# A change to a kernel

A Trainium2 kernel in raw Bass. Each change is traced through the code before it is run; then its result is given, and at the end why.

## The inputs

From the reference program:

~~~python
D_MODEL = 1024
BATCH = 1
SEQ = 512
DEPTH = 2
DEC_BATCH = 8
DEC_SEQ = 8
PAST_LEN = 1024
PAGE_SIZE = 128
HEAD_DIM = 64
N_HEADS_FOX = D_MODEL // (2 * HEAD_DIM)
N_HEADS_DIFF = D_MODEL // (4 * HEAD_DIM)
DIFF_VDIM = 2 * HEAD_DIM
FOX_WIDTH = N_HEADS_FOX * HEAD_DIM
DIFF_QK_WIDTH = N_HEADS_DIFF * 2 * HEAD_DIM
DIFF_V_WIDTH = N_HEADS_DIFF * DIFF_VDIM
L0_KV_WIDTH = FOX_WIDTH + DIFF_QK_WIDTH
N_HEADS_DSA = D_MODEL // HEAD_DIM
N_KV_DSA = N_HEADS_DSA // 4
IDX_HEADS = 4
IDX_DIM = 64
TOPK_MAX = 256
D_FF = ((8 * D_MODEL + 3 * 256 - 1) // (3 * 256)) * 256
ROPE_THETA = 10000.0
Q_BLOCK = 128
LAMBDA_INIT = 0.8 - 0.6 * math.exp(-0.3 * 0)
FORGET_BIAS_CENTER = 2.0
EPS = 1e-6
L0_WIDTHS = (FOX_WIDTH, FOX_WIDTH, FOX_WIDTH, N_HEADS_FOX, DIFF_QK_WIDTH, DIFF_QK_WIDTH, DIFF_V_WIDTH)
L1_WIDTHS = (N_HEADS_DSA * HEAD_DIM, N_KV_DSA * HEAD_DIM, N_KV_DSA * HEAD_DIM, IDX_HEADS * IDX_DIM, IDX_DIM, IDX_HEADS)
kernel_name = 'hybrid_fox_diff_dsa_step'
~~~

The reference program's inputs, by name, type and shape:

~~~text
x_prompt: float32 [1, 512, 1024]
x_sample: float32 [8, 8, 1024]
cache_l0_k: float32 [80, 128, 1024]
cache_l0_v: float32 [80, 128, 1024]
cache_l0_logf: float32 [80, 128, 8]
cache_l1_k: float32 [80, 128, 4, 64]
cache_l1_v: float32 [80, 128, 4, 64]
cache_l1_kidx: float32 [80, 128, 64]
page_table: int32 [8, 8]
attn_norm0: float32 [1024]
w_in0: float32 [1024, 3080]
b_f0: float32 [8]
qn_fox0: float32 [64]
kn_fox0: float32 [64]
qn_diff0: float32 [64]
kn_diff0: float32 [64]
lam_q1_0: float32 [64]
lam_k1_0: float32 [64]
lam_q2_0: float32 [64]
lam_k2_0: float32 [64]
subln0: float32 [128]
w_out0: float32 [1024, 1024]
ffn_norm0: float32 [1024]
w_gate0: float32 [1024, 2816]
w_up0: float32 [1024, 2816]
w_down0: float32 [2816, 1024]
attn_norm1: float32 [1024]
w_in1: float32 [1024, 1860]
qn_dsa1: float32 [64]
kn_dsa1: float32 [64]
w_out1: float32 [1024, 1024]
ffn_norm1: float32 [1024]
w_gate1: float32 [1024, 2816]
w_up1: float32 [1024, 2816]
w_down1: float32 [2816, 1024]
~~~

## The kernel

This version passes the check below. Parts that the changes do not touch are left out, as marked.

~~~python
from contextlib import ExitStack
import math
import numpy as np
import concourse.bass as bass
from concourse import mybir
P = 128
D_MODEL, SEQ, DEC_BATCH, DEC_SEQ = 1024, 512, 8, 8
PAST_LEN, PAGE_SIZE, HEAD_DIM = 1024, 128, 64
N_PAGES = PAST_LEN // PAGE_SIZE
SAMP = DEC_BATCH * DEC_SEQ
TOK = SEQ + SAMP
PT = SEQ // P
NT = PT + 1
KC = D_MODEL // P
# ... lines 15 to 19 left out
HEADS = 16
KVH = 4
IDXH = 4
KEYS = PAST_LEN + DEC_SEQ
BANK = 512
# ... lines 25 to 36 left out
ds = bass.ds
def rows_of(t):
    return P if t < PT else SAMP
def bc(ap, axis, n):
    shape = list(ap.shape)
    shape.insert(axis, n)
    return ap.unsqueeze(axis).to_broadcast(shape)
def constant_table():
    cols, at = [], {}
    def put(name, a):
        a = np.asarray(a, np.float32)
        full = np.zeros((P, a.shape[1]), np.float32)
        full[:a.shape[0]] = a
        at[name] = (sum(c.shape[1] for c in cols), a.shape[1])
# ... lines 51 to 62 left out
    put("page_tri", (s[:, None] // N_PAGES == s[None, :] // N_PAGES) & (s[:, None] < s[None, :]))
# ... lines 64 to 70 left out
    pos = np.concatenate([np.arange(SEQ), np.tile(PAST_LEN + np.arange(DEC_SEQ), DEC_BATCH), np.zeros(SAMP)])
# ... lines 72 to 80 left out
class Steps:
    def __init__(self, eng, sem, before=0):
        self.eng, self.sem, self.before, self.n = eng, sem, before, 0
    def ok(self, ins):
        self.n += 1
        return ins.then_inc(self.sem, 1)
    def wait(self):
        self.eng.wait_ge(self.sem, self.before + self.n)
class Kernel:
    pass
class Weights:
    SIZE = 4 * BANK
    def __init__(self, K, sem):
        self.K, self.tiles, self.issued, self.counts, self.landed = K, [], 0, [0, 0], []
# ... lines 95 to 138 left out
def gate_up_tile(wg, wu, c0):
    def parts(slot):
        view = slot.rearrange("p (a k n) -> p a k n", a=2, k=KC)
        return [(view[:, a], w[:, c0:c0 + P].rearrange("(k p) n -> p k n", p=P)) for a, w in enumerate((wg, wu))]
    return parts
def load_inputs(nc, K):
    dma, small = K.sem("tokens_landed"), K.sem("small_landed")
    with nc.Block() as block:
# ... lines 147 to 154 left out
        def _(act):
            pairs = [(K.head_gain[:, i, :], g.partition_broadcast(P)) for i, g in enumerate(K.head_gains)]
            pairs += [(K.subln_row[:, :], K.subln0.partition_broadcast(P)),
                      (K.bias_f[:, :], K.b_f0.partition_broadcast(P)),
                      (K.pages[:, :], K.page_table.rearrange("(a b) n -> a (b n)", a=1)),
                      (K.page_rows[:, :], K.page_table.rearrange("b (n a) -> (b n) a", a=1)),
                      (K.subln_col[:, :], K.subln0.rearrange("(p a) -> p a", a=1))]
            pairs += [(K.lams[:, i, :], g.partition_broadcast(P)) for i, g in enumerate(K.lam_vecs)]
            with nc.allow_non_contiguous_dma(reason="gains by feature: 16 KB once"):
                for i, g in enumerate(K.norm_gains):
# ... lines 165 to 174 left out
def norm_to_features(nc, K, gain, tag):
    squared, mean_ok, rstd_ok, scaled = (K.sem(f"{tag}_{x}") for x in ("squared", "mean_ok", "rstd_ok", "scaled"))
    turned, out_act, out_dve = (K.sem(f"{tag}_{x}") for x in ("turned", "out_act", "out_dve"))
    with ExitStack() as mem:
        sb = lambda name, shape: mem.enter_context(nc.sbuf_tensor(f"{tag}_{name}", shape, F32))
# ... lines 180 to 184 left out
        def out_of_psum(eng):
            for t in range(NT):
                n = rows_of(t)
                yield t
                for half in range(2):
# ... lines 190 to 193 left out
                    for j in range(4):
# ... lines 195 to 201 left out
                        else:
                            ins = eng.activation(hi, src, ACT.Copy, scale=g)
# ... lines 204 to 262 left out
def project(nc, K, parts, tag):
    names = ("multiplied", "squared", "mean_ok", "rstd_ok", "gained", "psum_free", "roped", "turned",
             "turned_out", "copied", "chain", "copies_stored", "passed")
    S = {n: K.sem(f"{tag}_{n}") for n in names}
# ... lines 267 to 296 left out
    for i, p in enumerate(parts):
# ... lines 298 to 307 left out
    with ExitStack() as mem:
        sb = lambda name, shape: mem.enter_context(nc.sbuf_tensor(f"{tag}_{name}", shape, F32))
        square = sb("square", [P, 2, BANK])
        ms = sb("ms", [P, 2, 8])
        rstd = sb("rstd", [P, 2, 8])
        xn = sb("xn", [P, 2, BANK])
        straight = sb("straight", [P, BANK])
        crossed = sb("crossed", [P, BANK])
        res = sb("res", [P, 3, BANK])
# ... lines 317 to 326 left out
        def _(pe):
            def turn(it):
# ... lines 329 to 331 left out
                for j, (src, _, _) in enumerate(it.p.turns):
# ... lines 333 to 337 left out
            for b, p in enumerate(parts):
                block_items = info[b * NT:(b + 1) * NT]
                for a, (tile, chunks) in enumerate(p.tiles):
# ... lines 341 to 344 left out
                    for t, it in enumerate(block_items):
# ... lines 346 to 348 left out
                        for k, c in enumerate(chunks):
# ... lines 350 to 363 left out
        def _(act):
            def turn_out(it):
# ... lines 366 to 368 left out
                for j, (_, dst, scale) in enumerate(todo):
                    src = K.ps[:, 6 + it.head % 2, j * P:j * P + n]
                    ins = act.activation(dst(it.t), src, ACT.Copy, scale=scale)
# ... lines 372 to 391 left out
            for i, it in enumerate(info):
# ... lines 393 to 427 left out
        def _(dve):
            s = Steps(dve, S["chain"])
            for i, it in enumerate(info):
# ... lines 431 to 447 left out
                if p.copies:
                    for k, (sl, dst, _, _, how) in enumerate(p.copies):
# ... lines 450 to 495 left out
                elif not p.heads:
                    dve.wait_ge(S["copied"], it.copy + 1)
                    dve.sem_inc(S["psum_free"], 1)
def forget_sums(nc, K):
    S = {n: K.sem("sums_" + n) for n in ("chain", "scanned", "summed", "out", "scratch", "broadcast", "lam_sum", "lam_exp")}
    S["pages_in"] = nc.alloc_semaphore(name="sums_pages_in")
    with ExitStack() as mem:
        sb = lambda name, shape: mem.enter_context(nc.sbuf_tensor("sums_" + name, shape, F32))
# ... lines 504 to 535 left out
        def _(dve):
            s = Steps(dve, S["chain"])
# ... lines 538 to 570 left out
        def _(sp):
# ... lines 572 to 576 left out
            for b in range(DEC_BATCH):
                dst = scr[b, :, 0:PAST_LEN].rearrange("h (j k) -> j h k", j=N_PAGES)
                sp.dma_start(dst, page_cum[b * N_PAGES:(b + 1) * N_PAGES, :, :]).then_inc(S["scratch"], 16)
            sp.wait_ge(S["out"], 3)
            sp.dma_start(scr[:, :, PAST_LEN:KEYS].rearrange("b h t -> h b t"),
                         new_row[:, :].rearrange("h (b t) -> h b t", b=DEC_BATCH)).then_inc(S["scratch"], 16)
            sp.wait_ge(S["scratch"], 16 * (2 + DEC_BATCH))
            sp.wait_ge(S["broadcast"], 16)
def prompt_attention(nc, K, tag, q_at, k_at, v_at, bias_at, diag, out_at, second):
    names = ("scored", "shifted", "exped", "turned", "turned_out", "weighed", "out", "chain")
    S = {n: K.sem(f"{tag}_{n}") for n in names}
    units = [(h, qt) for h in range(HEADS) for qt in range(PT)]
    n = len(units)
    with ExitStack() as mem:
        sb = lambda name, shape: mem.enter_context(nc.sbuf_tensor(f"{tag}_{name}", shape, F32))
        scores = sb("scores", [P, 3, SEQ])
        probs = sb("probs", [P, 3, SEQ])
        probs_t = sb("probs_t", [P, 3, SEQ])
        top, minus, total, scale, scale2 = (sb(x, [P, n]) for x in ("top", "minus", "total", "scale", "scale2"))
        block = mem.enter_context(nc.Block())
        @block.tensor
        def _(pe):
            for u in range(n + 3):
                if u < n:
                    h, qt = units[u]
# ... lines 602 to 604 left out
                    pe.matmul(K.ps[:, u % 3, 0:w], q_at(h, qt), k_at(h)[:, 0:w], start=True, stop=True)\
                      .then_inc(S["scored"], 1)
                if 2 <= u < n + 2:
# ... lines 608 to 611 left out
                    for j in range(units[v][1] + 1):
# ... lines 613 to 615 left out
                if u >= 3:
                    v = u - 3
                    h, qt = units[v]
# ... lines 619 to 621 left out
                    for j in range(qt + 1):
                        val = v_at(h, j)
                        ins = pe.matmul(K.ps[:, 6 + v % 2, 0:val.shape[1]], probs_t[:, v % 3, j * P:(j + 1) * P], val,
                                        start=(j == 0), stop=(j == qt))
                    ins.then_inc(S["weighed"], 1)
        @block.scalar
        def _(act):
            for u in range(n + 2):
                if u < n:
                    h, qt = units[u]
# ... lines 632 to 635 left out
                    src = scores[:, u % 3, 0:w] if bias_at(h, qt) is not None else K.ps[:, u % 3, 0:w]
                    act.activation(probs[:, u % 3, 0:w], src, ACT.Exp, bias=minus[:, u:u + 1],
                                   accum_out=total[:, u:u + 1]).then_inc(S["exped"], 1)
                if u >= 2:
                    v = u - 2
                    w = (units[v][1] + 1) * P
                    act.wait_ge(S["turned"], v + 1)
                    if v >= 3:
                        act.wait_ge(S["weighed"], v - 2)
                    act.activation(probs_t[:, v % 3, 0:w], K.ps[:, 3 + v % 3, 0:w], ACT.Copy).then_inc(S["turned_out"], 1)
        @block.vector
        def _(dve):
            s = Steps(dve, S["chain"])
            for u in range(n + 3):
                if u < n:
                    h, qt = units[u]
                    w = (qt + 1) * P
                    ps = K.ps[:, u % 3, 0:w]
                    dve.wait_ge(S["scored"], u + 1)
# ... lines 655 to 657 left out
                    bias = bias_at(h, qt)
                    if bias is not None:
                        if u >= 3:
                            dve.wait_ge(S["exped"], u - 2)
                        s.ok(dve.tensor_tensor_reduce(scores[:, u % 3, 0:w], ps, bias, 1.0, -3e38, ALU.add, ALU.max,
# ... lines 663 to 668 left out
                if u >= 3:
                    v = u - 3
                    h, qt = units[v]
                    dve.wait_ge(S["exped"], v + 1)
                    s.ok(dve.reciprocal(scale[:, v:v + 1], total[:, v:v + 1]))
                    s.wait()
                    dst = out_at(h, qt)
                    acc = K.ps[:, 6 + v % 2, 0:dst.shape[1]]
                    if second(h):
                        s.ok(dve.tensor_scalar(scale2[:, v:v + 1], scale[:, v:v + 1], K.minus_lam[:, 0:1], None,
                                               ALU.mult))
                        s.wait()
                        dve.wait_ge(S["weighed"], v + 1)
# ... lines 682 to 684 left out
                    else:
                        dve.wait_ge(S["weighed"], v + 1)
                        dve.tensor_scalar(dst, acc, scale[:, v:v + 1], None, ALU.mult).then_inc(S["out"], 1)
def turn_attention(nc, K, att, tag, subln):
    S = {n: K.sem(f"{tag}_{n}") for n in ("squared", "mean_ok", "rstd_ok", "normed", "chain", "turned", "out_act", "out_dve")}
    with ExitStack() as mem:
        sb = lambda name, shape: mem.enter_context(nc.sbuf_tensor(f"{tag}_{name}", shape, F32))
# ... lines 692 to 698 left out
        @block.tensor
        def _(pe):
            for t in range(PT):
                for half in range(2):
                    if subln and half:
                        pe.wait_ge(S["normed"], t + 1)
                    for j in range(4):
                        c = 4 * half + j
                        ins = pe.transpose(K.ps[:, 2 * t + half, j * P:(j + 1) * P], att[:, t, c * P:(c + 1) * P],
                                           K.c("ident"))
                    ins.then_inc(S["turned"], 1)
        @block.scalar
        def _(act):
            if subln:
                for t in range(PT):
                    if t >= 2:
                        act.wait_ge(S["mean_ok"], t - 1)
                    act.activation(square[:, t % 2, :], att[:, t, BANK:], ACT.Square).then_inc(S["squared"], 1)
            for u in range(2 * PT):
                act.wait_ge(S["turned"], u + 1)
                act.activation(feat_part(K.feat_hi, u), K.ps[:, u, :].rearrange("p (c n) -> p c n", c=4), ACT.Copy)\
                   .then_inc(S["out_act"], 1)
        @block.gpsimd
        def _(pool):
            if subln:
                for t in range(PT):
                    pool.wait_ge(S["mean_ok"], t + 1)
                    pool.tensor_tensor(rstd[:, t, :], ms[:, t, :], K.c("minus_half")[:, 0:DIFF], ALU.pow)\
                        .then_inc(S["rstd_ok"], 1)
        @block.vector
        def _(dve):
            s = Steps(dve, S["chain"])
            if subln:
                for t in range(PT):
                    dve.wait_ge(S["squared"], t + 1)
                    s.ok(dve.tensor_reduce(ms[:, t, :], square[:, t % 2, :].rearrange("p (h d) -> p h d", h=DIFF),
                                           AX, ALU.add))
                    s.wait()
                    dve.tensor_scalar(ms[:, t, :], ms[:, t, :], 1.0 / P, EPS, ALU.mult, ALU.add).then_inc(S["mean_ok"], 1)
                for t in range(PT):
                    view = att[:, t, BANK:].rearrange("p (h d) -> p h d", h=DIFF)
                    dve.wait_ge(S["rstd_ok"], t + 1)
                    s.ok(dve.tensor_tensor(view, view, bc(rstd[:, t, :], 2, P), ALU.mult))
                    s.wait()
                    dve.tensor_tensor(view, view, bc(K.subln_row8[:, :], 1, DIFF), ALU.mult).then_inc(S["normed"], 1)
            dve.wait_ge(S["turned"], 2 * PT)
            for u in range(2 * PT):
                dve.wait_ge(S["out_act"], u + 1)
                dve.tensor_tensor(feat_part(K.feat_lo, u), K.ps[:, u, :].rearrange("p (c n) -> p c n", c=4),
                                  feat_part(K.feat_hi, u).bitcast(F32), ALU.subtract).then_inc(S["out_dve"], 1)
def sample_attention(nc, K, tag, cache_k, cache_v, new_v, row_bias, bias_sel, width, chunks, fill_q, new_k, new_mask,
                     coef, out):
    names = ("q_ok", "turned_act", "turned_dve", "kt_act", "kt_dve", "scored", "new_out", "shifted",
             "exped", "scaled", "pt_turned", "pt_act", "pt_dve", "weighed", "o_copied", "o_turned", "chain", "chain_act",
             "new_v_in", "bias_in")
    S = {n: K.sem(f"{tag}_{n}") for n in names}
    k_in = [K.sem(f"{tag}_k_in_{j}") for j in range(N_PAGES)]
    v_in = [K.sem(f"{tag}_v_in_{j}") for j in range(N_PAGES)]
    per_bank = BANK // P // chunks if chunks <= 4 else 0
    units = [((j,), range(4 * a, 4 * a + 4)) for j in range(N_PAGES) for a in range(chunks // 4)] if chunks >= 4 else \
            [(range(j, j + per_bank), range(chunks)) for j in range(0, N_PAGES, per_bank)]
    half_units = len(units) // 2
    rows4 = [slice(32 * i, 32 * i + 32) for i in range(4)]
    group_chunks = [(2 * i, 2 * i + 1) if chunks == KC else (i // 2,) for i in range(4)]
    vw = width // 4
    with ExitStack() as mem:
        sb = lambda name, shape: mem.enter_context(nc.sbuf_tensor(f"{tag}_{name}", shape, F32))
        kslot = sb("kslot", [P, N_PAGES, width])
        vslot = sb("vslot", [P, N_PAGES, width])
        kt = [half.rearrange("p (c n) -> p c n", n=BANK)[:, 0:chunks, :] for half in (K.kt0[:, :], K.w_raw.rearrange("p a n -> p (a n)"))]
        qz = sb("qz", [P, chunks, P])
        vnew = sb("vnew", [DEC_SEQ, width])
        bias = sb("bias", [DEC_SEQ, KEYS])
        knew = sb("knew", [P, chunks, DEC_SEQ])
        snew = sb("snew", [P, DEC_SEQ])
        probs = sb("probs", [P, KEYS])
        pt = sb("pt", [P, N_PAGES, P])
        ptn = sb("ptn", [DEC_SEQ, P])
        st = sb("st", [P, 8])
        o_sb = sb("o_sb", [P, max(vw, P)])
# ... lines 779 to 823 stand in the diff
                    for x, (j, c) in enumerate((j, c) for c in cs for j in pages):
# ... lines 825 to 834 stand in the diff
                        ins = pe.transpose(K.ps[:, 5 + g, j * P:(j + 1) * P],
                                           probs[:, (4 * g + j) * P:(4 * g + j + 1) * P], K.c("ident"))
# ... lines 837 to 842 stand in the diff
                pe.wait_ge(S["pt_dve"], b + 1)
                for j in range(N_PAGES):
                    pe.wait_ge(v_in[j], b * 16 + 16)
                    for i in range(4):
                        pe.matmul(O[rows4[i], :], pt[:, j, rows4[i]], vslot[:, j, i * vw:(i + 1) * vw],
                                  start=(j == 0), stop=False)
                for i in range(4):
# ... lines 850 to 859 stand in the diff
            eng.wait_ge(S["turned_dve"] if i % 2 else S["turned_act"], (b + 1) * half_units + i // 2 + 1)
            j0 = pages[0] % 4
            dst = kt[g][:, cs[0]:cs[-1] + 1, j0 * P:(j0 + len(pages)) * P]
            src = K.ps[:, i % 2, :].rearrange("p (c n) -> p c n", c=len(cs))
            if i % 2:
                eng.tensor_copy(dst, src).then_inc(S["kt_dve"], 1)
            else:
                eng.activation(dst, src, ACT.Copy).then_inc(S["kt_act"], 1)
# ... lines 868 to 885 stand in the diff
            s0.ok(dve.memset(qz[:, :, :], 0.0))
            dve.memset(o_sb[:, :], 0.0)
            s0.wait()
# ... lines 889 to 901 stand in the diff
                else:
                    s.ok(dve.tensor_tensor(snew[:, :], NEWS, new_mask, ALU.add))
                s.ok(dve.tensor_reduce(st[:, 0:1], SC, mybir.AxisListType.XY, ALU.max))
                s.wait()
# ... lines 906 to 911 stand in the diff
                s.ok(dve.reciprocal(st[:, 7:8], st[:, 6:7]))
                s.wait()
                if coef is not None:
                    s.ok(dve.tensor_scalar(st[:, 2:3], st[:, 7:8], coef, None, ALU.mult))
# ... lines 916 to 931 stand in the diff
        square = mem.enter_context(nc.sbuf_tensor("subln_square", [P, DIFF, SAMP], F32))
        ms = mem.enter_context(nc.sbuf_tensor("subln_ms", [P, DIFF, SAMP], F32))
        root, inv, fix = (mem.enter_context(nc.sbuf_tensor(f"subln_{x}", [P, DIFF, SAMP], F32))
                          for x in ("root", "inv", "fix"))
        block = mem.enter_context(nc.Block())
        view = K.feat_s[:, 4:8, :]
        @block.scalar
        def _(act):
            act.activation(square[:, :, :], view, ACT.Square).then_inc(S["squared"], 1)
            act.wait_ge(S["mean_ok"], 1)
            act.activation(root[:, :, :], ms[:, :, :], ACT.Sqrt).then_inc(S["rstd_ok"], 1)
        @block.tensor
        def _(pe):
            pe.wait_ge(S["squared"], 1)
            pe.matmul(K.ps[:, 0, 0:DIFF * SAMP], K.c("ones"), square[:, :, :].rearrange("p h n -> p (h n)"),
                      start=True, stop=True).then_inc(S["summed"], 1)
        @block.vector
        def _(dve):
            s = Steps(dve, S["chain"])
            dve.wait_ge(S["summed"], 1)
            dve.tensor_scalar(ms[:, :, :], K.ps[:, 0, 0:DIFF * SAMP].rearrange("p (h n) -> p h n", h=DIFF),
                              1.0 / P, EPS, ALU.mult, ALU.add).then_inc(S["mean_ok"], 1)
            dve.wait_ge(S["rstd_ok"], 1)
            s.ok(dve.reciprocal(inv[:, :, :], root[:, :, :]))
            s.wait()
            s.ok(dve.tensor_tensor(fix[:, :, :], inv[:, :, :], inv[:, :, :], ALU.mult))
            s.wait()
            dve.wait_ge(S["mean_ok"], 1)
            s.ok(dve.tensor_tensor(fix[:, :, :], fix[:, :, :], ms[:, :, :], ALU.mult))
            s.wait()
            s.ok(dve.tensor_scalar(fix[:, :, :], fix[:, :, :], -0.5, 1.5, ALU.mult, ALU.add))
            s.wait()
            s.ok(dve.tensor_tensor(fix[:, :, :], fix[:, :, :], inv[:, :, :], ALU.mult))
            s.wait()
            s.ok(dve.scalar_tensor_tensor(out=view, in0=view, scalar=K.subln_col8[:, 0:1], in1=fix[:, :, :],
                                          op0=ALU.mult, op1=ALU.mult))
            s.wait()
def split_sample(nc, K, tag):
    hi_ok, lo_ok = K.sem(tag + "_hi_ok"), K.sem(tag + "_lo_ok")
    with nc.Block() as block:
        @block.vector
        def _(dve):
            dve.tensor_copy(K.feat_hi[:, :, SEQ:TOK], K.feat_s[:, :, :]).then_inc(hi_ok, 1)
            dve.wait_ge(hi_ok, 1)
            dve.tensor_tensor(K.feat_lo[:, :, SEQ:TOK], K.feat_s[:, :, :], K.feat_hi[:, :, SEQ:TOK].bitcast(F32),
                              ALU.subtract).then_inc(lo_ok, 1)
            dve.wait_ge(lo_ok, 1)
def add_product(nc, K, tag, lhs_at, tiles):
    W = K.weights
    multiplied, added, passed = (K.sem(f"{tag}_{x}") for x in ("multiplied", "added", "passed"))
    n_passed = 0
    for half in range(2):
        for tile, _ in tiles[half][:-1]:
            n_passed += 1
            W.used[tile] = (passed, n_passed)
        W.used[tiles[half][-1][0]] = (multiplied, NT * (half + 1))
    with nc.Block() as block:
        @block.sync
        def _(sp):
            W.load_up_to(sp, tiles[-1][-1][0] + 4)
        @block.tensor
        def _(pe):
            for half in range(2):
                first, last = tiles[half][0][1][0], tiles[half][-1][1][-1]
                for tile, chunks in tiles[half]:
                    W.ready(pe, tile)
                    hi, lo = (x[:, 0:len(chunks) * BANK].rearrange("p (k n) -> p k n", n=BANK)
                              for x in W.parts_of(tile))
                    for t in range(NT):
                        n, item = rows_of(t), half * NT + t
                        if item >= 8 and chunks[0] == first:
                            pe.wait_ge(added, item - 7)
                        for i, c in enumerate(chunks):
                            ins = three_passes(pe, K.ps[0:n, item % 8, :], lhs_at(c, t), (hi[:, i, :], lo[:, i, :]),
                                               c == first, c == last)
                        if chunks[-1] == last:
                            ins.then_inc(multiplied, 1)
                    if chunks[-1] != last:
                        ins.then_inc(passed, 1)
        @block.scalar
# ... lines 1012 to 1016 left out
        def _(dve):
            for half in range(2):
                for tile, _ in tiles[half][:-1]:
                    W.split_after(dve, tile, W.lo)
                for t in range(NT):
                    item, n = half * NT + t, rows_of(t)
                    dst = K.resid[0:n, t, half * BANK:(half + 1) * BANK]
# ... lines 1024 to 1028 left out
def gate_up(nc, K, tag, act_hi, act_lo, first, n_chunks):
    S = {n: K.sem(f"{tag}_{n}") for n in ("multiplied", "silu_ok", "up_ok", "hi_ok", "chunk_ok")}
# ... lines 1031 to 1033 left out
    assert n_chunks == 2 * LOOPS + 3
    for n in range(n_chunks):
        W.used[first + n] = (S["multiplied"], n + 1)
    with ExitStack() as mem:
# ... lines 1038 to 1040 left out
        def every_chunk(eng, step):
            with eng.Fori(0, LOOPS) as i:
# ... lines 1043 to 1046 left out
        def at(buf, n):
            start = ds(n * TOK, TOK) if not isinstance(n, int) else slice(n * TOK, (n + 1) * TOK)
# ... lines 1049 to 1082 left out
        def _(dve):
            dve.sem_inc(S["up_ok"], 2)
# ... lines 1085 to 1097 left out
            dve.sem_inc(S["chunk_ok"], 2)
            every_chunk(dve, step)
def select_keys(nc, K):
    names = ("kidx_turned", "kt_ok", "p_scored", "p_relu", "p_ok", "s_scored", "s_relu", "s_mixed", "s_out",
             "row_stored", "rows_in", "masked", "chain", "weights_in", "weights_out", "q_ok", "mask_stored")
    S = {n: K.sem("select_" + n) for n in names}
    kidx_in = [K.sem(f"select_kidx_in_{i}") for i in range(2)]
    row_stored = [K.sem(f"select_row_stored_{i}") for i in range(2)]
    with ExitStack() as mem:
        sb = lambda name, shape: mem.enter_context(nc.sbuf_tensor("select_" + name, shape, F32))
        relu = sb("relu", [P, 2, SEQ])
        pages = sb("pages", [P, 2, N_PAGES, HEAD_DIM])
        kt = sb("kt", [P, 2, 4, P])
        qs = sb("qs", [P, DEC_BATCH, IDXH, DEC_SEQ])
        wt = sb("wt", [IDXH * DEC_SEQ, DEC_BATCH])
        mix = sb("mix", [IDXH * DEC_SEQ, DEC_BATCH, DEC_SEQ])
# ... lines 1114 to 1121 left out
        B = range(DEC_BATCH)
        @block.sync
        def _(sp):
            for b in B:
                if b >= 2:
                    sp.wait_ge(S["kidx_turned"], b - 1)
                for j in range(N_PAGES):
                    n = b * N_PAGES + j
                    pid = sp.value_load(K.pages[0:1, n:n + 1], min_val=0, max_val=K.cache_l1_kidx.shape[0] - 1)
                    sp.dma_start(pages[:, b % 2, j, :], K.cache_l1_kidx[ds(pid, 1), :, :]
# ... lines 1132 to 1138 left out
            for x in row_stored:
                sp.wait_ge(x, 16 * DEC_BATCH // 2)
# ... lines 1141 to 1145 left out
        def _(pe):
            for u, (qt, h) in enumerate(p_units):
# ... lines 1148 to 1153 left out
            for b in B:
                pe.wait_ge(kidx_in[b % 2], 16 * N_PAGES * (b // 2 + 1))
                if b >= 1:
                    pe.wait_ge(S["kt_ok"], b)
                for j in range(0, N_PAGES, 2):
                    ins = pe.transpose(K.ps[:, 0, j // 2 * P:(j // 2 + 1) * P],
                                       pages[:, b % 2, j:j + 2, :].rearrange("p a d -> p (a d)"), K.c("ident"))
                ins.then_inc(S["kidx_turned"], 1)
                pe.wait_ge(S["kt_ok"], b + 1)
                pe.wait_ge(S["q_ok"], 1)
                if b >= 1:
                    pe.wait_ge(S["s_relu"], 2 * b)
                for j in range(N_PAGES):
                    lo = (j % 2) * HEAD_DIM
                    pe.matmul(K.ps[0:32, 1 + j % 2, j // 2 * P:(j // 2 + 1) * P],
                              qs[lo:lo + HEAD_DIM, b, :, :].rearrange("p h q -> p (h q)"),
                              kt[lo:lo + HEAD_DIM, b % 2, j // 2, :], start=True, stop=True)
# ... lines 1171 to 1176 left out
                for dst, lo, hi in ((K.ps[0:DEC_SEQ, 4, :], 0, BANK), (K.ps[0:DEC_SEQ, 5, :], BANK, PAST_LEN),
# ... lines 1178 to 1181 left out
        def _(act):
            act.dma_start(K.idx_weights, K.wi[0:SAMP, PT, :]).then_inc(S["weights_out"], 16)
            act.wait_ge(S["weights_out"], 16)
            with nc.allow_non_contiguous_dma(reason="256 words"):
                for h in range(IDXH):
                    act.dma_start(wt[h * DEC_SEQ:(h + 1) * DEC_SEQ, :],
                                   K.idx_weights[:, h:h + 1].rearrange("(b q) a -> q (b a)", b=DEC_BATCH))\
                        .then_inc(S["weights_in"], 16)
            for u, (qt, h) in enumerate(p_units):
# ... lines 1191 to 1195 left out
            for b in B:
# ... lines 1197 to 1199 left out
                act.activation(kt[:, b % 2, :, :], K.ps[:, 0, :].rearrange("p (j n) -> p j n", j=4), ACT.Copy)\
# ... lines 1201 to 1209 left out
        def _(dve):
            s = Steps(dve, S["chain"])
            for half in range(2):
                for par in range(2):
                    src = K.qi[par * HEAD_DIM:(par + 1) * HEAD_DIM, :, SEQ:TOK].rearrange(
                        "p c (b q) -> p b c q", b=DEC_BATCH)
# ... lines 1216 to 1218 left out
            s.ok(dve.tensor_tensor(mix[:, :, :], bc(K.c("idx_sel")[0:32, :], 1, DEC_BATCH),
                                   bc(wt[:, :], 2, DEC_SEQ), ALU.mult))
            s.wait()
            dve.sem_inc(S["q_ok"], 1)
            for u, (qt, h) in enumerate(p_units):
# ... lines 1224 to 1235 left out
            for b in B:
# ... lines 1237 to 1243 left out
                dve.sem_inc(S["s_out"], 1)
# ... lines 1245 to 1257 left out
            for i, v in enumerate(views):
# ... lines 1259 to 1271 left out
def two_layers(nc, K):
# ... lines 1273 to 1279 left out
    def products(w_out, wg, wu, wd):
        out = [by_halves(w_out, h * BANK, BANK) for h in range(2)]
        halves = []
        for f in range(2):
            gu = [W.add(gate_up_tile(wg, wu, (f * FH + i) * P)) for i in range(FH)]
            down = [[(W.add(column_tile(wd, f * FH + k, min(4, FH - k), h * BANK, BANK)), range(k, min(k + 4, FH)))
# ... lines 1286 to 1301 left out
    def ffn(tag, gain, halves):
        norm_to_features(nc, K, gain, tag + "n")
        with ExitStack() as mem:
# ... lines 1305 to 1308 left out
            for f, (gu, down) in enumerate(halves):
# ... lines 1310 to 1315 left out
    with ExitStack() as layer:
        sb = lambda mem, name, shape: mem.enter_context(nc.sbuf_tensor(name, shape, F32))
        qs, ks = sb(layer, "qs0", [P, KC, SAMP]), sb(layer, "ks0", [P, KC, SAMP])
        K.logf = sb(layer, "logf", [P, NT, FOX])
        with ExitStack() as pr:
# ... lines 1321 to 1336 left out
            def log_sigmoid_in(dve, dst, src, s):
                return dve.tensor_tensor(dst, src, K.bias_f[0:src.shape[0], :], ALU.add)
# ... lines 1339 to 1355 left out
        def fill_q0(dve, qz, b, ok):
            flat = qz[:, :, :].rearrange("p c n -> p (c n)")
            for half in range(2):
                rows = slice(half * HEAD_DIM, (half + 1) * HEAD_DIM)
                for c in range(KC):
                    col = c * P + 16 * c + 8 * half
                    ins = dve.tensor_copy(flat[rows, col:col + DEC_SEQ], qs[rows, c, ds(b * DEC_SEQ, DEC_SEQ)])
            ins.then_inc(ok, 1)
        def out0_fn(dve, OT, b):
            now = ds(b * DEC_SEQ, DEC_SEQ)
# ... lines 1366 to 1371 left out
        sample_attention(
            nc, K, "s0", K.cache_l0_k, K.cache_l0_v, lambda b: K.s_l0_v[ds(b * DEC_SEQ, DEC_SEQ), :],
            lambda b: K.fox_rows[ds(b, 1), :, :].rearrange("a h k -> (a h) k"), K.c("fox_sel")[0:FOX, :], D_MODEL, KC, fill_q0,
# ... lines 1375 to 1382 left out
    with ExitStack() as layer:
        sb = lambda mem, name, shape: mem.enter_context(nc.sbuf_tensor(name, shape, F32))
# ... lines 1385 to 1421 left out
        def fill_q1(dve, qz, b, ok):
            for half in range(2):
                rows = slice(half * HEAD_DIM, (half + 1) * HEAD_DIM)
                for g in range(2):
                    col = (8 * g + 4 * half) * DEC_SEQ
                    dst = qz[rows, g, col:col + 4 * DEC_SEQ].rearrange("p (r q) -> p r q", r=4)
                    ins = dve.tensor_copy(dst, qs[rows, 4 * g:4 * g + 4, ds(b * DEC_SEQ, DEC_SEQ)])
            ins.then_inc(ok, 1)
        def out1_fn(dve, OT, b):
            o = OT[0:HEAD_DIM, 0, :].rearrange("p (c a q) -> p c a q", c=KC, a=2)
            for half in range(2):
                dve.tensor_copy(K.feat_s[half * HEAD_DIM:(half + 1) * HEAD_DIM, :, ds(b * DEC_SEQ, DEC_SEQ)],
                                o[:, :, half, :])
        sample_attention(
            nc, K, "s1", K.cache_l1_k.rearrange("n k g d -> n k (g d)"), K.cache_l1_v.rearrange("n k g d -> n k (g d)"),
            lambda b: K.s_l1_v[ds(b * DEC_SEQ, DEC_SEQ), :],
            lambda b: K.mask_rows[ds(b, 1), :, :].rearrange("a q k -> (a q) k"), K.c("query_sel")[0:DEC_SEQ, :], 256, 2, fill_q1,
# ... lines 1439 to 1459 left out
    K.phase_sems = []
def log_sigmoid(nc, K, rows):
    S = {n: K.sem("logsig_" + n) for n in ("act", "dve", "stored")}
    with ExitStack() as mem:
# ... lines 1464 to 1468 left out
        def _(act):
            for i, (f, src) in enumerate(((ACT.Abs, K.logf), (ACT.Exp, e), (ACT.Ln, e))):
# ... lines 1471 to 1474 left out
                for p in parts:
                    act.activation(p(e), p(src), f, scale=-1.0 if f == ACT.Exp else 1.0).then_inc(S["act"], 1)
# ... lines 1477 to 1493 left out
def build(nc, ins, outs, const_in):
    with ExitStack() as ctx:
        sb = lambda name, shape, dt=F32: ctx.enter_context(nc.sbuf_tensor(name, shape, dt))
        K = Kernel()
        K.x_prompt, K.x_sample, K.cache_l0_k = ins["x_prompt"], ins["x_sample"], ins["cache_l0_k"]
        K.cache_l0_v, K.cache_l0_logf, K.cache_l1_k = ins["cache_l0_v"], ins["cache_l0_logf"], ins["cache_l1_k"]
        K.cache_l1_v, K.cache_l1_kidx, K.page_table = ins["cache_l1_v"], ins["cache_l1_kidx"], ins["page_table"]
        K.b_f0, K.subln0, K.w_in0 = ins["b_f0"], ins["subln0"], ins["w_in0"]
        K.w_out0, K.w_gate0, K.w_up0 = ins["w_out0"], ins["w_gate0"], ins["w_up0"]
        K.w_down0, K.w_in1, K.w_out1 = ins["w_down0"], ins["w_in1"], ins["w_out1"]
        K.w_gate1, K.w_up1, K.w_down1 = ins["w_gate1"], ins["w_up1"], ins["w_down1"]
        flat = lambda x: x.rearrange("b t d -> (b t) d")
        heads_flat = lambda x: x.rearrange("b t g d -> (b t) (g d)")
        K.y_prompt, K.y_sample = outs["y_prompt"], outs["y_sample"]
        K.p_l0_k, K.p_l0_v, K.p_l0_logf = flat(outs["p_l0_k"]), flat(outs["p_l0_v"]), flat(outs["p_l0_logf"])
        K.p_l1_kidx, K.s_l0_k, K.s_l0_v = flat(outs["p_l1_kidx"]), flat(outs["s_l0_k"]), flat(outs["s_l0_v"])
        K.s_l0_logf, K.s_l1_kidx = flat(outs["s_l0_logf"]), flat(outs["s_l1_kidx"])
        K.p_l1_k, K.p_l1_v, K.s_l1_k = heads_flat(outs["p_l1_k"]), heads_flat(outs["p_l1_v"]), heads_flat(outs["s_l1_k"])
        K.s_l1_v = heads_flat(outs["s_l1_v"])
        K.phase_sems = []
# ... lines 1514 to 1517 left out
        K.sem = sem
        K.const_in = const_in
        K.head_gains = [ins[n] for n in ("qn_fox0", "kn_fox0", "qn_diff0", "kn_diff0", "qn_dsa1", "kn_dsa1")]
        K.norm_gains = [ins[n] for n in ("attn_norm0", "ffn_norm0", "attn_norm1", "ffn_norm1")]
        K.lam_vecs = [ins[n] for n in ("lam_q1_0", "lam_k1_0", "lam_q2_0", "lam_k2_0")]
        scratch = lambda name, shape: nc.dram_tensor(name, shape, F32, kind="Internal").ap()
        K.prompt_rows = scratch("prompt_rows", (FOX, SEQ))
        K.fox_rows = scratch("fox_rows", (DEC_BATCH, FOX, KEYS))
        K.idx_rows = scratch("idx_rows", (DEC_BATCH, DEC_SEQ, KEYS))
        K.mask_rows = scratch("mask_rows", (DEC_BATCH, DEC_SEQ, KEYS))
        K.idx_weights = scratch("idx_weights", (SAMP, IDXH))
        K.ps = ctx.enter_context(nc.psum_tensor("ps", [P, 8, BANK], F32))
        K.resid = sb("resid", [P, NT, D_MODEL])
        feat_hi_at = nc.sbuf_base
        K.feat_hi = sb("feat_hi", [P, KC, TOK], F32R)
        feat_lo_at = nc.sbuf_base
        K.feat_lo = sb("feat_lo", [P, KC, TOK], F32R)
        K.att = nc.alloc_sbuf_tensor_at("att", [P, PT, D_MODEL], F32, offset=feat_lo_at)
        K.minus_c = nc.alloc_sbuf_tensor_at("minus_c", [P, FOX, SEQ], F32, offset=feat_hi_at)
        K.mask = nc.alloc_sbuf_tensor_at("mask", [P, PT, SEQ], F32, offset=feat_hi_at)
        K.kt0 = nc.alloc_sbuf_tensor_at("kt0", [P, 2 * Weights.SIZE], F32, offset=feat_hi_at)
        K.feat_s = sb("feat_s", [P, KC, SAMP])
        K.w_raw = sb("w_raw", [P, 2, Weights.SIZE])
        K.w_hi, K.w_lo = sb("w_hi", [P, 2, Weights.SIZE], F32R), sb("w_lo", [P, 2, Weights.SIZE], F32R)
        K.const = sb("const", [P, const_in.shape[1]])
        K.c = lambda name: K.const[:, CONST_AT[name][0]:CONST_AT[name][0] + CONST_AT[name][1]]
        K.gain_cols = sb("gain_cols", [P, 4, KC])
        K.head_gain = sb("head_gain", [P, 6, HEAD_DIM])
        K.subln_row, K.subln_col = sb("subln_row", [P, P]), sb("subln_col", [P, 1])
        K.subln_row8, K.subln_col8 = sb("subln_row8", [P, P]), sb("subln_col8", [P, 1])
        K.bias_f = sb("bias_f", [P, FOX])
        K.pages = sb("pages", [1, DEC_BATCH * N_PAGES], I32)
        K.page_rows = sb("page_rows", [DEC_BATCH * N_PAGES, 1], I32)
        K.lams = sb("lams", [P, 4, HEAD_DIM])
        K.lam, K.minus_lam, K.coef = sb("lam", [P, 1]), sb("minus_lam", [P, 1]), sb("coef", [P, 1])
# ... lines 1553 to 1557 left out
_OUTS = {'y_prompt': (1, SEQ, D_MODEL), 'y_sample': (DEC_BATCH, DEC_SEQ, D_MODEL),
         'p_l0_k': (1, SEQ, 1024), 'p_l0_v': (1, SEQ, 1024), 'p_l0_logf': (1, SEQ, FOX),
         'p_l1_k': (1, SEQ, KVH, HEAD_DIM), 'p_l1_v': (1, SEQ, KVH, HEAD_DIM), 'p_l1_kidx': (1, SEQ, HEAD_DIM),
         's_l0_k': (DEC_BATCH, DEC_SEQ, 1024), 's_l0_v': (DEC_BATCH, DEC_SEQ, 1024),
         's_l0_logf': (DEC_BATCH, DEC_SEQ, FOX), 's_l1_k': (DEC_BATCH, DEC_SEQ, KVH, HEAD_DIM),
         's_l1_v': (DEC_BATCH, DEC_SEQ, KVH, HEAD_DIM), 's_l1_kidx': (DEC_BATCH, DEC_SEQ, HEAD_DIM)}
def kernel(**inputs):
# ... lines 1565 to 1569 left out
    arrays, ins, outs = {"in_const_dram": CONST}, {}, {}
    for name in _INS:
        a = _np.ascontiguousarray(inputs[name])
        arrays[f"in_{name}_dram"] = a
        ins[name] = nc.dram_tensor(f"in_{name}_dram", a.shape, _mybir.dt.from_np(a.dtype), kind="ExternalInput").ap()
    const_in = nc.dram_tensor("in_const_dram", CONST.shape, _mybir.dt.float32, kind="ExternalInput").ap()
    for name, shape in _OUTS.items():
        outs[name] = nc.dram_tensor(f"out_{name}_dram", shape, _mybir.dt.float32, kind="ExternalOutput").ap()
# ... lines 1578 to 1580 left out
~~~

## The check

Each version is built for the chip and then run in the instruction-level simulator with its race detector on. The run must end, and the outputs must be finite and agree with the reference within bounds. A version can fail by a data race, a semaphore race, a deadlock, NaN or inf, wrong values, a read of memory that it has not written, or a refusal by the build. The simulator fills memory that was never written with NaN and refuses most reads of bytes that still belong to an earlier tile. The race detector takes semaphore waits and drains, with what follows from them, as order. Queue order serves between TensorE's matmuls and transposes, except in the row-tile case below; on another engine it does not order a compute instruction's write after an earlier compute instruction's read, whatever the distance. It also counts as data races, when nothing orders them, two engines on one PSUM bank and 32-partition quadrant, reads included; two matmuls from different row tiles of one tiling mode into one bank and quadrant; and two Pool instructions in which different Q7 cores both read or both write the same 16 partitions, the cores being counted from each operand's start partition. A wait on an engine's compute instruction covers its earlier compute instructions. Most reads of SBUF or PSUM bytes last written under another tensor's name are refused, padding included.

## Change 1, to the kernel above

~~~diff
--- before.py
+++ after.py
@@ -779,45 +779,44 @@
         block = mem.enter_context(nc.Block())
         SC, NEWS, NEWT, O = K.ps[:, 2:4, :], K.ps[:, 4, 0:DEC_SEQ], K.ps[0:DEC_SEQ, 4, P:2 * P], K.ps[:, 7, 0:vw]
         OT = K.ps[:, 4, 2 * P:4 * P].rearrange("p (x n) -> p x n", x=2)
+        n = len(units)
+        cuts = (0, 7, 10, 12, 16) if n == 16 else (0, n // 2, n // 2 + 1, n, n)
+        stretch = [range(cuts[x], cuts[x + 1]) for x in range(4)]
+        LAST = DEC_BATCH - 1
         @block.sync
         def _(sp):
-            with sp.Fori(0, DEC_BATCH) as b:
-                ids = [sp.value_load(K.pages[0:1, ds(b * N_PAGES + j, 1)], min_val=0, max_val=cache_k.shape[0] - 1)
-                       for j in range(N_PAGES)]
-                for j in range(N_PAGES):
+            def page_ids(b):
+                return [sp.value_load(K.pages[0:1, ds(b * N_PAGES + j, 1)], min_val=0, max_val=cache_k.shape[0] - 1)
+                        for j in range(N_PAGES)]
+            def load_k(b, ids, pages_of):
+                for j in pages_of:
                     i = [n for n, (pages, _) in enumerate(units) if j in pages][-1]
                     sp.wait_ge(S["turned_dve"] if i % 2 else S["turned_act"], b * half_units + i // 2 + 1)
                     sp.dma_start(kslot[:, j, :], cache_k[ds(ids[j], 1), :, :].rearrange("a k d -> (a k) d"))\
                       .then_inc(k_in[j], 16)
+            def load_bias(b):
                 sp.wait_ge(S["scored"], b * 3 + 1)
                 sp.dma_start(bias[:, :], row_bias(b)).then_inc(S["bias_in"], 16)
+            def load_v(b, ids):
                 sp.wait_ge(S["weighed"], b + 1)
                 sp.dma_start(vnew[:, :], new_v(b)).then_inc(S["new_v_in"], 16)
                 for j in range(N_PAGES):
                     sp.dma_start(vslot[:, j, :], cache_v[ds(ids[j], 1), :, :].rearrange("a k d -> (a k) d"))\
                       .then_inc(v_in[j], 16)
+            load_k(0, page_ids(0), range(N_PAGES))
+            load_bias(0)
+            with sp.Fori(0, LAST) as b:
+                ids, next_ids = page_ids(b), page_ids(b + 1)
+                load_k(b + 1, next_ids, range(N_PAGES // 2))
+                load_v(b, ids)
+                load_k(b + 1, next_ids, range(N_PAGES // 2, N_PAGES))
+                load_bias(b + 1)
+            load_v(LAST, page_ids(LAST))
         @block.tensor
         def _(pe):
-            pe.sem_inc(S["turned_act"], half_units)
-            pe.sem_inc(S["turned_dve"], half_units)
-            pe.sem_inc(S["weighed"], 1)
-            pe.sem_inc(S["scored"], 1)
-            with pe.Fori(0, DEC_BATCH) as b:
-                def scores(g):
-                    pe.wait_ge(S["kt_act"], (b * 2 + g + 1) * (half_units // 2) + 1)
-                    pe.wait_ge(S["kt_dve"], (b * 2 + g + 1) * (half_units // 2) + 1)
-                    score_groups(SC[:, g, :], bias[:, g * BANK:(g + 1) * BANK], lambda c: kt[g][:, c, :])
-                def score_groups(dst, bias_row, keys_at):
-                    pe.matmul(dst, bias_sel, bias_row, start=True, stop=True)
-                    for x in range(len(group_chunks[0])):
-                        for i in range(4):
-                            c = group_chunks[i][x]
-                            ins = pe.matmul(dst[rows4[i], :], qz[:, c, rows4[i]], keys_at(c), start=False,
-                                            stop=True, skip_group_check=True)
-                    ins.then_inc(S["scored"], 1)
-                pe.wait_ge(S["q_ok"], b + 1)
-                pe.wait_ge(S["bias_in"], b * 16 + 16)
-                for i, (pages, cs) in enumerate(units):
+            def turn_k(b, which):
+                for i in which:
+                    pages, cs = units[i]
                     for j in pages:
                         pe.wait_ge(k_in[j], b * 16 + 16)
                     pe.wait_ge(S["kt_dve"] if i % 2 else S["kt_act"], b * half_units + i // 2 + 1)
@@ -825,10 +824,23 @@
                         ins = pe.transpose(K.ps[:, i % 2, x * P:(x + 1) * P], kslot[:, j, c * P:(c + 1) * P],
                                            K.c("ident"))
                     ins.then_inc(S["turned_dve"] if i % 2 else S["turned_act"], 1)
-                    if i == half_units:
-                        scores(0)
-                scores(1)
+            def score_groups(dst, bias_row, keys_at):
+                pe.matmul(dst, bias_sel, bias_row, start=True, stop=True)
+                for x in range(len(group_chunks[0])):
+                    for i in range(4):
+                        c = group_chunks[i][x]
+                        ins = pe.matmul(dst[rows4[i], :], qz[:, c, rows4[i]], keys_at(c), start=False,
+                                        stop=True, skip_group_check=True)
+                ins.then_inc(S["scored"], 1)
+            def scores(b):
+                pe.wait_ge(S["q_ok"], b + 1)
+                pe.wait_ge(S["bias_in"], b * 16 + 16)
+                for g in range(2):
+                    pe.wait_ge(S["kt_act"], (b * 2 + g + 1) * (half_units // 2) + 1)
+                    pe.wait_ge(S["kt_dve"], (b * 2 + g + 1) * (half_units // 2) + 1)
+                    score_groups(SC[:, g, :], bias[:, g * BANK:(g + 1) * BANK], lambda c: kt[g][:, c, :])
                 score_groups(NEWS, bias[:, PAST_LEN:KEYS], lambda c: knew[:, c, :])
+            def turn_probs(b):
                 pe.wait_ge(S["scaled"], b + 1)
                 for g in range(2):
                     for j in range(4):
@@ -837,6 +849,7 @@
                     if g == 1:
                         ins = pe.transpose(NEWT, probs[:, PAST_LEN:KEYS], K.c("ident"))
                     ins.then_inc(S["pt_turned"], 1)
+            def weigh(b):
                 pe.wait_ge(S["new_v_in"], b * 16 + 16)
                 pe.wait_ge(S["o_copied"], b + 1)
                 pe.wait_ge(S["pt_act"], b + 1)
@@ -850,10 +863,29 @@
                     ins = pe.matmul(O[rows4[i], :], ptn[:, rows4[i]], vnew[:, i * vw:(i + 1) * vw],
                                     start=False, stop=True)
                 ins.then_inc(S["weighed"], 1)
+            def turn_o(b):
                 pe.wait_ge(S["o_copied"], b + 2)
                 for x in range(0, vw, P):
                     ins = pe.transpose(OT[:, x // P, :], o_sb[:, x:x + P], K.c("ident"))
                 ins.then_inc(S["o_turned"], 1)
+            pe.sem_inc(S["turned_act"], half_units)
+            pe.sem_inc(S["turned_dve"], half_units)
+            pe.sem_inc(S["weighed"], 1)
+            pe.sem_inc(S["scored"], 1)
+            turn_k(0, range(len(units)))
+            scores(0)
+            with pe.Fori(0, LAST) as b:
+                turn_k(b + 1, stretch[0])
+                turn_probs(b)
+                turn_k(b + 1, stretch[1])
+                weigh(b)
+                turn_k(b + 1, stretch[2])
+                turn_o(b)
+                turn_k(b + 1, stretch[3])
+                scores(b + 1)
+            turn_probs(LAST)
+            weigh(LAST)
+            turn_o(LAST)
         def kt_out(eng, i, b):
             pages, cs = units[i]
             g = pages[0] // 4
@@ -868,18 +900,31 @@
         @block.scalar
         def _(act):
             act.sem_inc(S["kt_act"], 1)
-            with act.Fori(0, DEC_BATCH) as b:
-                act.wait_ge(S["scored"], b * 3 + 1)
-                for i in range(0, len(units), 2):
-                    kt_out(act, i, b)
+            def keys(b, which):
+                for i in which:
+                    if i % 2 == 0:
+                        kt_out(act, i, b)
+            def exps(b):
                 act.wait_ge(S["shifted"], b + 1)
                 act.activation(probs[:, 0:PAST_LEN].rearrange("p (g k) -> p g k", g=2), SC, ACT.Exp, bias=st[:, 3:4],
                                accum_out=st[:, 4:5]).then_inc(S["exped"], 1)
                 act.activation(probs[:, PAST_LEN:KEYS], snew[:, :], ACT.Exp, bias=st[:, 3:4],
                                accum_out=st[:, 5:6]).then_inc(S["exped"], 1)
+            def probs_out(b):
                 act.wait_ge(S["pt_turned"], b * 2 + 1)
                 act.activation(pt[:, 0:4, :], K.ps[:, 5, :].rearrange("p (j n) -> p j n", j=4), ACT.Copy)\
                    .then_inc(S["pt_act"], 1)
+            keys(0, range(len(units)))
+            with act.Fori(0, LAST) as b:
+                act.wait_ge(S["scored"], b * 3 + 4)
+                keys(b + 1, stretch[0][:2])
+                exps(b)
+                keys(b + 1, stretch[0][2:])
+                probs_out(b)
+                for x in (1, 2, 3):
+                    keys(b + 1, stretch[x])
+            exps(LAST)
+            probs_out(LAST)
         @block.vector
         def _(dve):
             s0 = Steps(dve, S["chain"])
@@ -889,13 +934,14 @@
             dve.sem_inc(S["kt_dve"], 1)
             dve.sem_inc(S["o_copied"], 1)
             STEPS = 6 + (0 if coef is None else 1)
-            with dve.Fori(0, DEC_BATCH) as b:
-                s = Steps(dve, S["chain"], b * STEPS + 1)
-                dve.wait_ge(S["scored"], b * 3 + 1)
+            def queries(b):
                 dve.tensor_copy(knew[:, :, :], new_k[:, :, ds(b * DEC_SEQ, DEC_SEQ)])
                 fill_q(dve, qz, b, S["q_ok"])
-                for i in range(1, len(units), 2):
-                    kt_out(dve, i, b)
+            def keys(b, which):
+                for i in which:
+                    if i % 2:
+                        kt_out(dve, i, b)
+            def shift(b, s):
                 dve.wait_ge(S["scored"], b * 3 + 4)
                 if new_mask is None:
                     s.ok(dve.tensor_copy(snew[:, :], NEWS))
@@ -906,6 +952,7 @@
                 s.ok(dve.tensor_reduce(st[:, 1:2], snew[:, :], AX, ALU.max))
                 s.wait()
                 dve.tensor_scalar(st[:, 3:4], st[:, 0:1], st[:, 1:2], -1.0, ALU.max, ALU.mult).then_inc(S["shifted"], 1)
+            def scale(b, s):
                 dve.wait_ge(S["exped"], b * 2 + 2)
                 s.ok(dve.tensor_scalar(st[:, 6:7], st[:, 4:5], st[:, 5:6], None, ALU.add))
                 s.wait()
@@ -916,16 +963,40 @@
                     s.wait()
                 r = st[:, 7:8] if coef is None else st[:, 2:3]
                 dve.tensor_scalar(probs[:, :], probs[:, :], r, None, ALU.mult).then_inc(S["scaled"], 1)
+            def probs_out(b, s):
                 dve.wait_ge(S["pt_turned"], b * 2 + 2)
                 s.ok(dve.tensor_copy(ptn[:, :], NEWT))
                 assert s.n == STEPS
                 dve.tensor_copy(pt[:, 4:8, :], K.ps[:, 6, :].rearrange("p (j n) -> p j n", j=4))\
                    .then_inc(S["pt_dve"], 1)
                 s.wait()
+            def o_out(b):
                 dve.wait_ge(S["weighed"], b + 2)
                 dve.tensor_copy(o_sb[:, 0:vw], O).then_inc(S["o_copied"], 1)
+            def finish(b):
                 dve.wait_ge(S["o_turned"], b + 1)
                 out(dve, OT, b)
+            queries(0)
+            keys(0, range(len(units)))
+            with dve.Fori(0, LAST) as b:
+                s = Steps(dve, S["chain"], b * STEPS + 1)
+                shift(b, s)
+                keys(b + 1, stretch[0][:4])
+                scale(b, s)
+                keys(b + 1, stretch[0][4:])
+                probs_out(b, s)
+                queries(b + 1)
+                keys(b + 1, stretch[1])
+                o_out(b)
+                keys(b + 1, stretch[2])
+                finish(b)
+                keys(b + 1, stretch[3])
+            s = Steps(dve, S["chain"], LAST * STEPS + 1)
+            shift(LAST, s)
+            scale(LAST, s)
+            probs_out(LAST, s)
+            o_out(LAST)
+            finish(LAST)
 def sample_subln(nc, K):
     S = {n: K.sem("subln_" + n) for n in ("squared", "summed", "mean_ok", "rstd_ok", "chain")}
     with ExitStack() as mem:
~~~

### Trace

1. Hunks in order.
 - Setup: `n`, `cuts`, `stretch`, `LAST` = 7. s0 has chunks = 8, so 16 units, half_units 8, cuts (0,7,10,12,16). s1 has chunks = 2, per_bank 2, so 4 units, half_units 2, cuts (0,2,3,4,4).
 - sync: K pages of sample b+1 are loaded around V of b; touches kslot, bias, vnew, vslot, k_in, v_in, bias_in, new_v_in.
 - tensor: turns of b+1 are interleaved with turn_probs, weigh and turn_o of b; banks 0/1, 2-4, 5/6, 7.
 - scalar: kt_out for b+1 around exps and probs_out.
 - vector: queries(b+1) sits after probs_out(b); keys are interleaved; `o_out` and `finish` keep their bodies.

2. Bank 0/1 handshake. PE waits `kt_act >= b*half_units + i//2 + 1`; ACT starts it with one increment. Unit i=0, b=0 needs 1: met. Unit 2 needs 2, after unit 0's copy. For b=1, unit 0 needs 9, which is the seed plus eight copies. `turned_act` is seeded 8; unit 0 of b=0 brings 9, matching kt_out's `(b+1)*8 + i//2 + 1`. Order among units is unchanged, so the counts hold.

3. kslot reuse. load_k(b+1) waits for `(b+1)*half_units + i//2 + 1`, i being the last unit using page j. In s0, j=0 has units 0 and 1, last i=1: turned_dve ≥ 9 for b=1, i.e. unit 1 of sample 0 done. Its unit 0 transpose is earlier on PE and covered by a wait on a later PE instruction. The load for b=0 uses the seed: 0*8+0+1=1 ≤ 8, and j=7 (i=15) needs 8. Met.

4. kt overwrite against scores. kt_out(b+1) writes kt[0], which scores(b) reads. ACT waits `scored >= b*3+4`: seed 1 plus 3 per sample, so after scores(0) the value is 4. At b=0 this is 4, and at b=6 it is 22 = 1+21. On DVE `shift(b)` waits the same before keys(b+1). For the first sample, keys(0) has no wait: does kt alias feat_hi or w_raw in use? Nothing in this block does so; the old wait was met by the seed. Closed by the wait on `scored` at `b * 3 + 4`, on ACT and on DVE.

5. Do the scores wait for all keys? scores(b) g=1 waits kt_act `(b*2+2)*(half_units//2)+1` = 9 for s0, b=0; all eight copies plus the seed. For s1 half_units//2 = 1: g=0 needs 2, g=1 needs 3, and two copies per engine plus one make 3. Those agree. Could g=0 be met while a kt[0] copy is missing? Units 0-7 cover pages 0-3, four per engine, 1+4=5. Good.

6. SC and NEWS (banks 2-4) overwritten by scores(b+1). Readers: DVE reduce of SC and snew copy in shift(b), ACT exp in exps(b). PE waits before scores(b+1): q_ok b+2, kt counts. queries(b+1) follows scale(b), which waited for `exped`; q_ok is therefore after the exps and shift's reads. Bank 4 also holds NEWT (copied by DVE in probs_out(b), with `s.wait()`) and OT, read by `finish(b)`. scores(b+1) writes NEWS in bank 4: is finish(b) before it? In s0 keys(b+1, stretch[3]) follows finish(b) on DVE and contains units 13 and 15; PE waits kt_dve for these, and a wait on a compute instruction covers earlier compute instructions of its engine. In s1 stretch[3] = range(4,4) is empty. The last DVE key unit is unit 3, in stretch[2] = range(3,4), and `keys(b+1, stretch[2])` precedes `finish(b)`. So in s1 no increment after finish exists before PE's scores(b+1).

7. Is that a real race in s1? PE order: weigh(b), turn_k(b+1, {3}), turn_o(b), nothing, scores(b+1). turn_o writes OT in bank 4 columns 256-511. scores(b+1) waits q_ok b+2 (queries(b+1), before o_out), bias_in, kt counts (units 2 and 3). None depends on finish(b), which waits `o_turned >= b+1`. bias_in: load_bias(b+1) waits `scored >= (b+1)*3+1`, met after scores(b), and follows load_k and load_v; load_v(b) waits `weighed >= b+1`, meaning sample b-1. Nothing reaches finish(b). Then score_groups(NEWS) writes bank 4 columns 0-7, all quadrants, while out1_fn reads OT[0:64] in bank 4: different engines, same bank and quadrants 0 and 1. Does `kt_dve` give order? Unit 3's copy precedes finish in DVE order; it covers earlier ones only.

8. Could the previous kernel's loop have ordered it? There, unit copies of b+1 followed out(b) on DVE, so kt_dve covered it. The change removes that for s1. Does s1 really have `chunks` 2? The call passes `256, 2, fill_q1`, so width 256, chunks 2, per_bank = 512//128//2 = 2, units at j = 0,2,4,6: four units. `n == 16` fails and cuts = (0, 2, 3, 4, 4). Confirmed. PE's later waits only help afterwards: shift(b+1) reads NEWS after finish.

9. Does the detector have other order through fori back edges? Fori is per engine here; PE's scores(b+1) is in the same trip as finish(b), so a back edge cannot order them, unless the omitted Bass machinery inserted a wait, which no line shows. Also feat_s written by out is no part of PE's waits. Time gap: between turn_o and NEWS, PE runs bias matmul and four score matmuls for two g's, each 512 columns. The Trainium skill's PSUM page puts same bank and quadrant, reads included, under the collision hazard; the detector judges order rather than the gap.

10. Remaining places. qz: queries(b+1) writes qz and knew, read by scores(b), and `shift(b)` waited scored b*3+4. pt: ACT probs_out(b+1) writes pt[0:4], read by weigh(b); pt_turned for b+1 follows weigh(b) on PE. NEWT in bank 4 in turn_probs(b+1) likewise follows waits on `scaled`, after finish(b). turn_o(b) writing bank 4 waits o_copied b+2, after the NEWT copy. vslot: load_v(b) waits weighed b+1. The bias row: load waits scored b*3+1, after scores(b-1). v_in and k_in are one load per sample, so no shared increments in flight: load_k(b+1) follows turns of b, which waited k_in.

11. Deadlock check, s0: PE turn_k(b+1, 0..6) needs kt copies of units 0-4. ACT has stretch[0][:2] = units 0,1, then exps(b) needing shifted; DVE shift waits scored only. DVE keys [:4] does units 1,3, then scale after exped; ACT exps needs unit 0 only. Then units 5 (DVE) and 2,4,6 (ACT) follow. turn_probs waits scaled. Sync: load_k(b+1) first half pages 0-3 covers units 0-7, then load_v(b) waits weighed b+1 (sample b-1): met. stretch[1] = 7,8,9 needs page 4, loaded after load_v(b); no cycle. s1: stretch[0] = units 0,1, pages 0-3; unit 2 pages 4,5 similarly. STEPS count is unchanged.

12. DMA value loads: page_ids(b+1) within Fori gives up to b+1 = 7, in bounds; sixteen live registers on SP is double the former eight, and the register limit is not stated.

13. Forecast: the s1 path has one unordered pair, DVE's `out` reading OT in bank 4 against PE's next NEWS matmul into bank 4, present in every trip 0 to 6. Everything else closes. The register count on sync is a lesser risk, and a build refusal would precede. A data race is expected.

Verdict before the run: it fails with a data race (chance of passing: 13 in 100).

### Result

The version failed with a data race.

~~~text
PsumBankConflict: PSUM bank conflict (core 0): PE WRITE(ps) and the earlier DVE READ(ps) both use PSUM bank 4, partitions 0-31, and nothing orders them: the earlier instruction is DVE instruction #1855 and engine PE is only synchronized with DVE instructions through #1853.
Prior Instruction I-14403 : DVE TensorCopy out=[dt.float32@feat_s_set:R[DVE_tmp_14408][[512, 64], [64, 8], [1, 8]]] in=[dt.float32@ps_set+2312:[[4096, 64], [16, 8], [1, 8]]] 
Current Instruction I-14176 :  PE Matmult out=[dt.float32@ps_set+2048:[[4096, 128], [1, 8]]] in=[dt.float32@s1_bias_set+1024:[[1032, 8], [1, 8]], dt.float32@const_set+896:[[1858, 8], [1, 128]]] start_tensor_calc=True stop_tensor_calc=True tile_size=(32, 128) tile_position=(0, 0) 
~~~

## Why change 1 failed

Another version passed the same check. Against the failing version:

~~~diff
--- before.py
+++ after.py
@@ -780,7 +780,8 @@
         SC, NEWS, NEWT, O = K.ps[:, 2:4, :], K.ps[:, 4, 0:DEC_SEQ], K.ps[0:DEC_SEQ, 4, P:2 * P], K.ps[:, 7, 0:vw]
         OT = K.ps[:, 4, 2 * P:4 * P].rearrange("p (x n) -> p x n", x=2)
         n = len(units)
-        cuts = (0, 7, 10, 12, 16) if n == 16 else (0, n // 2, n // 2 + 1, n, n)
+        cuts = (0, 7, 10, 12, 16) if n == 16 else (0, 2, 3, 3, 4)
+        assert len(cuts) == 5 and cuts[4] == n and cuts[3] < n
         stretch = [range(cuts[x], cuts[x + 1]) for x in range(4)]
         LAST = DEC_BATCH - 1
         @block.sync
~~~

In s1, `chunks` is 2, so `units` has four entries and the failing `cuts` are (0, 2, 3, 4, 4): `stretch[2]` is unit 3 and `stretch[3]` is empty. DVE copies unit 3 in `keys(b + 1, stretch[2])` before `finish(b)`, whose `out1_fn` reads OT in bank 4. On PE, `turn_o(b)` is then followed at once by `scores(b + 1)`. Its waits on `q_ok`, `bias_in`, `kt_act` and `kt_dve` can all be met without `finish(b)`, since the DVE work among them comes earlier in DVE order, so the NEWS bias matmul may enter bank 4 during that read. The message's read starts at ps+2312, which is 2048 + 256 + 8: the second copy of `out1_fn`. DVE #1853 is unit 3's key copy, which PE's wait on `kt_dve` covers.

The earlier loop had `fill_q` and all key copies of the next sample after `out(b)`, so `q_ok` and `kt_dve` covered the read.

The repair's `(0, 2, 3, 3, 4)` puts unit 3 into `stretch[3]`, after `finish(b)`. The wait for kt_dve at 2b + 5 needs that copy, so this is a cure. The added assert demands a non-empty last stretch.

The check's bank-and-quadrant rule decides. The PSUM page calls such an overlap a hardware error if the two meet in time, with wrong data for the colliding read; whether they meet on a chip was not run.

The trace in hindsight. The forecast was right. Step 6 decided it, with step 7: "no increment after finish exists before PE's scores(b+1)", which the message confirms. One detail of step 7 is false: "turn_o writes OT in bank 4 columns 256-511". In s1, `vw` is 256 // 4 = 64, so `range(0, vw, P)` gives one transpose, into columns 256-383; the bank is the same and the finding stands. Step 8 names only `kt_dve` as the old protection; `q_ok` gave it too, and earlier. Step 12 left the register limit open: both versions got through the build, which settles it. The passing run also shows the checker raising nothing at the places closed in steps 2 to 5, 10 and 11.

To carry over. When a loop is software-pipelined by cutting work into stretches, check each configuration for an empty stretch: an order carried by an increment inside it, such as a PSUM read before the next matmul into that bank, disappears.
